# A change to a kernel

A Trainium2 kernel in raw Bass. Each change is traced through the code before it is run; then its result is given, and at the end why.

## The inputs

From the reference program:

~~~python
D_MODEL = 1024
BATCH = 1
SEQ = 256
DEPTH = 2
MIX_WIDTH = D_MODEL
RWKV_WIDTH = MIX_WIDTH // 2
HEAD_SIZE = 64
RWKV_HEADS = RWKV_WIDTH // HEAD_SIZE
DECAY_LORA = 64
AAA_LORA = 64
MV_LORA = 32
GATE_LORA = 128
RWKV_COLS = 3 * RWKV_WIDTH + DECAY_LORA + AAA_LORA + GATE_LORA
POOL_WIDTH = MIX_WIDTH - RWKV_WIDTH
POOL_WINDOWS = (2, 4, 8, 16)
POOL_GROUP = POOL_WIDTH // len(POOL_WINDOWS)
IN_COLS = RWKV_COLS + POOL_WIDTH
GN_EPS = 64e-5
NORM_EPS = 1e-6
N_KEYS = 128
N_EXPERTS = N_KEYS * N_KEYS
PEER_HEADS = 8
PEER_QDIM = 256
PEER_HALF = PEER_QDIM // 2
PEER_TOPK = 16
TOK_BLOCK = 128
N_A_LAYERS = DEPTH // 2
N_B_LAYERS = DEPTH - N_A_LAYERS
D_RNN = D_MODEL
LRU_HEADS = 4
LRU_BLOCK = D_RNN // LRU_HEADS
CONV_WIDTH = 4
LRU_C = 8.0
MLA_HEADS = 16
QK_NOPE = 64
QK_ROPE = 32
V_HEAD = 64
Q_LORA = 384
KV_LORA = 256
ROPE_THETA = 10000.0
Q_BLOCK = 128
ATTN_SCALE = 1.0 / math.sqrt(QK_NOPE + QK_ROPE)
N_EXPERTS_2 = N_KEYS * N_KEYS
PEER_HALF_2 = PEER_QDIM // 2
def setup_inputs(seed=0):
    out = dict(first_inputs(seed))
    for name, value in second_inputs(seed + 1).items():
        if name != "x":
            out[name + "_2"] = value
    return out
def setup_inputs(seed=0):
    import zlib
    import numpy as np
    out = dict(_drawn_inputs(seed))
    spreads = {}
    factors = {'ln1_g': 4.77,
     'w_up': 5.05,
     'a0': 3.014,
     'a_up': 3.254,
     'vres_down': 5.455,
     'vres_mu': 6.845,
     'vres_v0': 5.183,
     'vres_up': 5.301,
     'k_k': 43.416,
     'k_a': 4.692,
     'r_k': 3.383,
     'lnx_g': 23.485,
     'lnx_b': 21.514,
     'pool_scale': 5.471,
     'ln2_g': 3.833,
     'lnf_g': 3.636,
     'norm_mix_g_2': 2.712,
     'norm_ffn_g_2': 3.09,
     'lru_ba_2': 8.0,
     'lru_bx_2': 5.598,
     'kv_ada_b_2': 5.929,
     'kv_norm_g_2': 8.0,
     'mla_kv_latent_g_2': 7.328,
     'mla_q_latent_g_2': 8.0,
     'final_g_2': 7.761}
    for name, (base, spread) in spreads.items():
        noise = np.random.default_rng([zlib.crc32(name.encode()), seed]).standard_normal(out[name].shape)
        drawn = base * np.exp(spread * noise) if base else spread * noise
        out[name] = __import__('jax').numpy.asarray(drawn.astype(out[name].dtype))
    for name, factor in factors.items():
        out[name] = (out[name] * factor).astype(out[name].dtype)
    return out
~~~

## The kernel

This version passes the check below. Parts that the changes do not touch are left out, as marked.

~~~python
from contextlib import ExitStack, contextmanager
import numpy as np
import concourse.bass as bass
from concourse import mybir
F32 = mybir.dt.float32
F32R = mybir.dt.float32r
U32 = mybir.dt.uint32
I32 = mybir.dt.int32
ALU = mybir.AluOpType
ACT = mybir.ActivationFunctionType
AX = mybir.AxisListType
P = 128
T = 256
D = 1024
DC = D // P
TT = T // P
# ... lines 17 to 22 left out
KEYS = 128
EXPERTS = KEYS * KEYS
# ... lines 25 to 31 left out
LOWEST = -3.0e38
RAW = 4
SPL = 2
# ... lines 35 to 58 left out
SEGS = {}
# ... lines 60 to 63 left out
def _plan():
    n = w = 0
    for l in range(4):
# ... lines 67 to 72 left out
        for name, count in mix + [(f"q{l}", 16)]:
            SEGS[name] = (n, count, "w", w)
            n, w = n + count, w + count
        SEGS[f"u{l}"] = (n, KEYS, "u", l)
        n += KEYS
# ... lines 78 to 80 left out
        SEGS[f"v{l}"] = (n, KEYS, "v", l)
        n += KEYS
    return w
NW = _plan()
TAKEN = {}
_e = 0
for _name in SEGS:
    TAKEN[_name] = _e
    if _name[0] != "v":
        _e += SEGS[_name][1]
TURNED = [6, 12, 18, 26]
FOLD_ORDER = [[], [0, 1, 2, 3, 4, 5], [0, 1, 2, 3, 4, 5], [6, 7, 0, 1, 2, 3, 4, 5]]
LATE_AT = 2 * G4 * T + 4 * (T + 16) + 15 * T
LRU_LATE = 8216
FOLD_AT = [[], [None, 2048, LATE_AT, LATE_AT + 1024, LATE_AT + 2048, None],
           [None, 2048, LRU_LATE, LRU_LATE + 1024, LRU_LATE + 2048, None], [None, 2048, 3072, 4096, 14080, 15104, 16128, 17152]]
FOLD_STEPS = (3, 5, 7, 9, 11, 13, 14, 15)
# ... lines 98 to 105 stand in the diff
EB = 4
POOL_FROM, POOL_TO = 2, 4
GATE_BANKS = [4, 6]
GROUPS = T // 8
LRU_BANKS = [2, 4, 6, 2]
POOL_BANKS = [6, 7, 2, 3]
NCONST = 14
PRODUCTS = []
# ... lines 114 to 124 left out
def in_loops(eng, name, a, b, body):
    tiles_in_loops(eng, SEGS[name][0] + a, b - a, lambda n, j, k, i: body(n, j, k + a, i))
# ... lines 127 to 140 left out
class Seen:
# ... lines 142 to 157 left out
    def link(self, ins, sem=None):
        sem = sem or self.chain_sem
        ins.then_inc(sem, 1)
        self(sem)
    @contextmanager
    def loop(self, turns, per):
# ... lines 164 to 168 left out
        assert got == per, (got, per)
# ... lines 170 to 172 left out
def build(nc, x_in_dram, w_tiles, u_tiles, v_tiles, params, consts, lora, lru_w, mla_w, mla_uv, keys_t, pool_inv,
          positions, out):
    with ExitStack() as ctx:
# ... lines 176 to 179 left out
        arena = sb("arena", [P, KEYS * T])
        raw = sb("raw", [P, RAW, D])
        t_hi = sb("t_hi", [P, SPL, D], F32R)
        t_lo = sb("t_lo", [P, SPL, D], F32R)
# ... lines 184 to 192 left out
        acc = sb("acc", [P, D])
# ... lines 194 to 203 left out
        def carve(spec):
            at, got = 0, {}
            for name, shape in spec:
                size = int(np.prod(shape))
                v = arena[:, at:at + size]
# ... lines 209 to 213 left out
            assert at <= KEYS * T, at
            return got
        act_at = arena[:, :].rearrange("p (b q e t) -> p b q e t", b=KEYS // EB, e=EB, t=4)
        act_quads = arena[:, :].rearrange("p (b q x) -> p b q x", b=KEYS // EB, x=4 * EB)
        def act_slot(k, i):
            if i is None:
                return act_at[:, k // EB, :, k % EB, :]
            return act_at[:, bass.ds(i + k // EB, 1), :, k % EB, :].rearrange("p b q t -> p (b q) t")
# ... lines 222 to 227 left out
        rk = carve([("A", quad), ("B", quad), ("zp", (4, T + 16)), ("rw", (15, T)), ("late", (3, D)), ("dec", quad),
                    ("d1", quad), ("Pinv", quad), ("Pprev", quad), ("kk", quad), ("kp", quad), ("tmp", quad),
                    ("Pc", quad), ("a", quad), ("gate", quad), ("K", quad), ("R", quad), ("bonus", quad), ("y", quad),
# ... lines 231 to 242 left out
        assert at_end + 3 * 512 <= KEYS * T
        free = [a + 512 * k for a, n in free for k in range(n)]
        pair_blocks = [arena[:, a:a + 512].rearrange("p (j g k) -> p j g k", j=2, g=G4) for a in free]
        lr = carve([("w", (DC, T)), ("gate", (DC, T)), ("rp", (DC, T + 3)), ("xc", (DC, T)), ("late", (3, D)),
                    ("rg", (DC, T)), ("ig", (DC, T)), ("a", (DC, T)), ("tau", (DC, T)), ("sq", (DC, T)),
                    ("hs", (DC, T)), ("wts", (32, P)), ("sp", (5, DC))])
        assert LRU_LATE == 3 * DC * T + DC * (T + 3)
        ml = carve([("w", (DC, T)), ("ck", (2, T)), ("krz", (2, T)), ("cq", (3, T)), ("uq", (48, P)),
                    ("uk", (16, P)), ("uv", (2, D)), ("late", (4, D)), ("kn", (DC, T)), ("kr", (T,)), ("qn", (DC, T)),
                    ("qr", (4, T)), ("cos", (T,)), ("sin", (T,)), ("ang", (T,)), ("v", (TT, D)), ("mbias", (TT, T)),
                    ("s", (2, 2, TT, T)), ("pT", (2, TT, T)), ("posi", (T,)), ("posf", (T,)), ("posq", (TT,)),
                    ("posqi", (TT,)), ("st", (4, 8)), ("sq", (3, T)), ("rinv", (T,))])
        ml["tmp"] = ml["s"][:, 0].rearrange("p h q t -> p (h q) t")
        ml["qs"] = ml["pT"].rearrange("p h q t -> p (h q) t")
        def ml_at(name):
            return {"uq": DC * T + 7 * T}[name]
        choice = [("s2", (P,)), ("cand", (HEADS, 256)), ("c2", (256,)), ("eq", (HEADS // 2, TOPK, TOPK)),
                  ("val", (16, TOPK)), ("idx", (16, TOPK)), ("idf", (16, TOPK)), ("cs", (HEADS, TOPK)),
                  ("ci", (HEADS, TOPK)), ("hat", (2, HEADS, TOPK)), ("hatu", (2, HEADS, TOPK)),
# ... lines 262 to 270 stand in the diff
        oh1 = sb("oh1", [P, 2, 4, P])
        by_row = sb("by_row", [P, 2 * TT])
        eps = sb("eps", [P, 1])
        root_of_row, rinv_of_row = by_row[:, 0:TT], by_row[:, TT:2 * TT]
        oh2 = sb("oh2", [P, 2, 4, P])
        fold_bufs = [v[:, :, :, :].rearrange("p a q k -> p (a q k)") for v in (oh1, oh2)]
        quad_buf = lambda n: rk[n].rearrange("p g t -> p (g t)")
        flat_of = lambda a: arena[:, a:a + D]
        dve_bufs = [rk["late"][:, 1, :], rk["late"][:, 2, :], flat_of(at_pa), flat_of(at_pa + 4 * (T + 16))]
        first_accs = [quad_buf("a"), quad_buf("gate"), fold_bufs[1], fold_bufs[0], acc[:, :],
                      rk["late"][:, 0, :]]
        def late_acc(l, turn, i=None):
            a = FOLD_AT[l][turn]
            if a is None:
                return acc[:, :]
            return arena[:, a:a + D] if i is None else arena[:, bass.ds(i * D + a, D)]
# ... lines 287 to 289 left out
                c[name] = pair_blocks.pop(0)
        for c in pair_at:
            c.update(U0=c["Z"], RpT=c["XTa"])
        states = pair_blocks.pop(0)
        def chunks_of(src, k):
            return src[:, :, k * 2 * CH:(k + 1) * 2 * CH].rearrange("p g (j t) -> p j g t", j=2)
        for k, c in enumerate(pair_at):
            c.update(A=chunks_of(rk["A"], k), B=chunks_of(rk["B"], k), K=chunks_of(rk["K"], k),
# ... lines 298 to 306 stand in the diff
        loaded = [sem(f"loaded{k}") for k in range(RAW)]
        hi_done = sem("hi_done")
        lo_done = sem("lo_done")
        tile_used = sem("tile_used")
        taken = sem("taken")
        par_in = sem("par_in")
        x_in = sem("x_in")
        small_in = sem("small_in")
# ... lines 315 to 414 left out
        ones_in = sem("ones_in")
        act_up = sem("act_up")
        sel_ready = sem("sel_ready")
# ... lines 418 to 423 left out
        gated = sem("gated")
# ... lines 425 to 432 left out
        def _(sp):
# ... lines 434 to 440 left out
            for name, (first, count, source, s0) in SEGS.items():
                def load(n, j, k, i, name=name, source=source, s0=s0):
                    if i is None and n < RAW:
                        sp.wait_ge(folded, FIRST - RAW + n + 1)
                    elif i is None and name == "out0" and n - RAW < SEGS[name][0]:
                        sp.wait_ge(late0_folded, n - SEGS[name][0] + 16 - RAW + 1)
# ... lines 447 to 451 left out
                    elif source == "u":
                        src = u_tiles[bass.ds(s0 * KEYS + k, 1)].rearrange("a p n -> p (a n)")
# ... lines 454 to 488 left out
        def _(pool):
            seen = Seen(pool, chains["pool"])
            def fetch_late(l):
                first, count = ADA[l]
                pool.wait_ge(gated, T // 8 * l)
                for t in range(count):
                    if t >= 2:
                        pool.wait_ge(late_folded, FOLDS_BEFORE[l] + t - 1)
                    tile = 8 * FOLD_ORDER[l][t // 8] + t % 8
                    pool.dma_start(fold_bufs[t % 2], w_tiles[first + tile]).then_inc(ada_in[t % 2], 16)
# ... lines 499 to 505 stand in the diff
                    for q in range(POOL_FROM, POOL_TO):
                        t = 8 * m + q
                        ins = pool.tensor_scalar(hot_cols[m % 2][:, q, :], iota, sel[:, 1, t:t + 1], sel[:, 2, t:t + 1],
                                                 ALU.is_equal, ALU.mult)
                    ins.then_inc(pooled, 1)
            for l in range(4):
                if l:
                    if l == 2:
# ... lines 514 to 527 left out
                else:
                    pool.dma_start(ml["posi"].bitcast(I32), positions[0:1, :].broadcast_to([P, T])).then_inc(pos_in, 16)
                    for tt in range(TT):
# ... lines 531 to 533 left out
                    pool.dma_start(arena[:, a:a + 64 * P].rearrange("p (m k) -> p m k", k=P), mla_w).then_inc(small_in, 16)
                    pool.dma_start(ml["uv"], mla_uv).then_inc(small_in, 16)
                pool.wait_ge(h_split, DC * HSPLIT[f"ffn{l}"])
                pool.dma_start(tk["keys"], keys_t[l]).then_inc(keys_in, 16)
# ... lines 538 to 541 left out
        def _(act):
            seen = Seen(act, chains["act"])
            def upper(n, j, i, name):
                early = (FIRST if name == "in0" else FIRST + 16) // RAW
                turn = (j // RAW + 1 + early) if i is None else i + (j // RAW + 1 + early)
                act.wait_ge(loaded[j % RAW], turn * 16)
                if j >= SPL:
                    act.wait_ge(tile_used, n - SPL + 1)
                act.copy(t_hi[:, j % SPL, :], raw[:, j % RAW, :]).then_inc(hi_done, 1)
            def ahead(name):
                first = SEGS[name][0]
                upper(first, first, None, name)
                upper(first + 1, first + 1, None, name)
            def uppers_and_squares(name, then):
                first, count = SEGS[name][:2]
                for k in range(2, count):
                    upper(first + k, first + k, None, name)
                    if k >= 3:
                        act.wait_ge(taken, TAKEN[name] + k - 2)
                        square_of(k - 3)
                upper(first + count, first + count, None, then)
                for c in range(count - 3, count):
                    act.wait_ge(taken, TAKEN[name] + c + 1)
                    square_of(c)
            def project(name, take_out, then=None):
                first, count = SEGS[name][:2]
                def step(n, j, k, i):
                    upper(n, j, i, name)
                    take_out(k, j % 2).then_inc(taken, 1)
                tiles_in_loops(act, first + 2, count - 2, step)
                for k in (count - 2, count - 1):
                    act.wait_ge(tile_used, first + k + 1)
                    take_out(k, (first + k) % 2).then_inc(taken, 1)
                    if then:
                        upper(first + k + 2, first + k + 2, None, then)
# ... lines 577 to 595 left out
            def rwkv(l):
                rw, name = rk["rw"], f"in{l}"
                first, count = SEGS[name][:2]
                got, s = TAKEN[name], 2 + l
                quarter = lambda bank, g: ps[:, bank + g // 2, (g % 2) * T:(g % 2 + 1) * T]
                k_k, k_a = pcol(f"k_k{l}"), pcol(f"k_a{l}")
                def beside(p):
                    if p + s == 1:
                        act.wait_ge(taken, got + 1)
                        act.activation(rw[0:64, 12, :], rw[0:64, 12, :], ACT.Tanh).then_inc(lora_in, 1)
                    if p + s == 2:
                        act.wait_ge(taken, got + 2)
                        act.activation(rw[:, 13, :], rw[:, 13, :], ACT.Sigmoid).then_inc(lora_in, 1)
                    if 1 <= p <= 4:
                        g = p - 1
                        act.wait_ge(taken, got + s + p)
# ... lines 612 to 650 left out
                    elif p in (11, 12):
                        for g in (2 * p - 22, 2 * p - 21):
                            ins = act.copy(rk["gate"][:, g, :], quarter(6, g))
# ... lines 654 to 656 left out
                for k in range(count):
                    n, m = first + k, IN_ORDER[l][k]
                    if k + 2 < count:
                        upper(n + 2, n + 2, None, name)
                    act.wait_ge(tile_used, n + 1)
                    if 14 <= m < 18:
                        act.wait_ge(taken, got + k)
                        act.copy(rk["zp"][:, m - 14, 16:], ps[:, n % 2, 0:T]).then_inc(taken, 1)
# ... lines 665 to 697 left out
            def lru():
                first, count = SEGS["lin"][:2]
                got = TAKEN["lin"]
                rg, ig, tau, a, sq, sp = (lr[n] for n in ("rg", "ig", "tau", "a", "sq", "sp"))
                def sigmoids(h):
                    seen(gates_mm)
                    for c in (2 * h, 2 * h + 1):
                        for gate, to, bias in ((0, rg, "ba"), (1, ig, "bx")):
                            ins = act.activation(to[:, c, :], ps[:, LRU_BANKS[h] + gate, (c % 2) * T:(c % 2 + 1) * T],
# ... lines 707 to 729 left out
                for k in range(count):
                    n = first + k
                    if k + 2 < count:
                        upper(n + 2, n + 2, None, "lin")
                    act.wait_ge(tile_used, n + 1)
                    to = lr["rp"][:, k, 3:] if k < 8 else lr["gate"][:, k - 8, :]
                    act.copy(to, ps[:, n % 2, 0:T]).then_inc(taken, 1)
# ... lines 737 to 762 left out
                act.wait_ge(taken, got + 16)
                for c in range(DC):
                    act.activation(lr["gate"][:, c, :], lr["gate"][:, c, :], ACT.Gelu).then_inc(gelu_out, 1)
                ahead("lout")
                split_upper(mix_ready)
            def attention():
# ... lines 769 to 775 left out
                def exps(h):
                    seen(sc_ready)
                    s, st = ml["s"][:, (h // 2) % 2, h % 2], ml["st"][:, h % 4]
                    for q in range(TT):
# ... lines 780 to 791 left out
                first = SEGS["dq"][0]
                for k in range(3):
                    if k == 0:
                        upper(first + 2, first + 2, None, "dq")
                    act.wait_ge(tile_used, first + k + 1)
                    act.copy(ml["cq"][:, k, :], ps[:, (first + k) % 2, 0:T]).then_inc(taken, 1)
# ... lines 798 to 827 left out
            def modulate_for(which, then):
                first = SEGS[then][0]
# ... lines 830 to 839 left out
                elif which.startswith("ffn"):
                    norm()
                    upper(first + 1, first + 1, None, then)
# ... lines 843 to 854 left out
            def distances(l, m):
                act.wait_ge(sel_ready, TT * (l + 1))
                if m >= 2:
                    act.wait_ge(gates_t, GROUPS * l + m - 1)
                for q in range(4):
                    t = 8 * m + 4 + q
                    ins = act.activation(hot_cols[m % 2][:, 4 + q, :], iota, ACT.Abs, bias=sel[:, 1, t:t + 1], scale=-1.0)
                ins.then_inc(away_done, 1)
            def weights(l, m):
                act.wait_ge(away_done, GROUPS * l + m + 1)
                for q in range(4):
                    t = 8 * m + 4 + q
                    ins = act.activation(hot_cols[m % 2][:, 4 + q, :], hot_cols[m % 2][:, 4 + q, :], ACT.Relu,
                                         bias=sel[:, 2, t:t + 1], scale=minus_w[:, 4 * m + q:4 * m + q + 1])
                ins.then_inc(weighted, 1)
# ... lines 870 to 887 stand in the diff
                    for b in range(4):
                        seen(score_mm)
                        act.copy(tk["sc"][:, tt, 4 * b:4 * b + 4, :].rearrange("p a k -> p (a k)"),
                                 ps[:, 2 + b, :]).then_inc(score_out, 1)
                name = f"u{l}"
# ... lines 893 to 899 stand in the diff
                        act.activation(tk["e"][:, 2], tk["e"][:, 2], ACT.Exp).then_inc(sm_exp, 1)
                    if k == SC_SLOT + 2:
                        seen(ranked)
# ... lines 903 to 916 stand in the diff
                def step(n, j, k, i):
                    upper(n, j, i, name)
                    upper_gated(j - first + 1, i, j + 1)
                upper_gated(0, None, first)
                upper_gated(1, None, first + 1)
                tiles_in_loops(act, first + 1, KEYS - 2, step)
                upper(first + KEYS - 1, first + KEYS - 1, None, name)
                act.wait_ge(tile_used, first + KEYS)
                for tt in range(TT):
# ... lines 926 to 948 left out
        def _(dve):
# ... lines 950 to 952 left out
            def lower(n, j, name):
                dve.wait_ge(hi_done, n + 1)
                tts(t_lo[:, j % SPL, :], raw[:, j % RAW, :], t_hi[:, j % SPL, :].bitcast(F32),
                    ALU.subtract).then_inc(lo_done, 1)
            def ahead(name):
                first = SEGS[name][0]
                lower(first, first, name)
                lower(first + 1, first + 1, name)
            def lowers(name):
                first, count = SEGS[name][:2]
                tiles_in_loops(dve, first + 2, count - 2, lambda n, j, k, i: lower(n, j, name))
            def at(k):
                return bass.ds(k, 1) if not isinstance(k, int) else slice(k, k + 1)
            def add_products(name, gate, then):
                first, count = SEGS[name][:2]
                def take_out(k, b):
                    return stt(x[:, k, :], ps[:, b, 0:T], gate[:, k:k + 1], x[:, k, :], ALU.mult, ALU.add)
# ... lines 970 to 972 left out
                for k in range(2, count):
                    lower(first + k, first + k, name)
                    take_out(k - 2, (first + k) % 2).then_inc(taken, 1)
                    if k >= 5:
                        link(add_square(k - 4))
                for k in (count - 2, count - 1):
                    dve.wait_ge(tile_used, first + k + 1)
                    take_out(k, (first + k) % 2).then_inc(taken, 1)
                    if k == count - 2:
                        lower(first + count, first + count, then)
                        link(add_square(4))
                        add_square(5).then_inc(squares_added, 1)
                dve.wait_ge(taken, TAKEN[name] + count)
# ... lines 986 to 994 left out
            def fold_first(a, b):
                for k in range(a, b):
                    dve.wait_ge(loaded[k % RAW], 16 * (k // RAW + 1))
                    g, kc = divmod(k, 8)
# ... lines 999 to 1003 left out
            def first_norm():
# ... lines 1005 to 1009 left out
                lower(SEGS["in0"][0], SEGS["in0"][0], "in0")
# ... lines 1011 to 1014 left out
                lower(SEGS["in0"][0] + 1, SEGS["in0"][0] + 1, "in0")
            def fold_late0(count):
                for _ in range(count):
                    t = len(late0)
                    late0.append(t)
                    g, kc = divmod(t, 8)
                    place = FIRST + SEGS["in0"][1] + t
# ... lines 1022 to 1028 left out
            def fold_mid(t):
                dve.wait_ge(mid_in[t % 4], 16 * (t // 4 + 1))
                g, kc = divmod(t, 8)
# ... lines 1032 to 1064 left out
            def norm(g, scale, shift, then, begun=False):
                first = SEGS[then][0]
# ... lines 1067 to 1069 left out
                elif not begun:
                    lower(first, first, then)
# ... lines 1072 to 1076 left out
                if then != "dq":
                    lower(first + 1, first + 1, then)
# ... lines 1079 to 1082 left out
            def rwkv(l):
# ... lines 1084 to 1087 left out
                first, count = SEGS[name][:2]
# ... lines 1089 to 1101 left out
                def beside(p):
# ... lines 1103 to 1108 left out
                    elif p == 6:
                        seen(kp_in)
                        dve.wait_ge(taken, TAKEN[name] + s + 4)
                        link(tts(kp, kp, k_in, ALU.mult))
                    elif p == 7:
                        dve.wait_ge(taken, TAKEN[name] + s + 6)
                        reach(0)
                        reach(1)
                    elif p == 8:
                        dve.wait_ge(taken, TAKEN[name] + s + 8)
# ... lines 1119 to 1136 left out
                    elif p == 14:
                        tts(rk["B"], rk["B"], Pinv, ALU.mult)
                        if l:
                            seen(vres_out)
                            dve.wait_ge(taken, TAKEN[name] + s + 12)
# ... lines 1142 to 1147 left out
                for k in range(count):
                    n, m = first + k, IN_ORDER[l][k]
                    if k + 2 < count:
                        lower(n + 2, n + 2, name)
                    if k == 1:
                        dve.memset(rk["zp"][:, :, 0:16], 0.0)
                    if not 14 <= m < 18:
                        m = min(m, 14)
                        seen(zm_done)
                        stt(rw[:, m, 1:], ps[:, n % 2, 0:T - 1], mu[:, m:m + 1], rw[:, m, 1:], ALU.mult, ALU.add)\
                            .then_inc(taken, 1)
# ... lines 1159 to 1161 left out
                dve.wait_ge(taken, TAKEN[name] + count)
# ... lines 1163 to 1271 left out
                for g in range(G4):
                    tts(wide[:, g, :], y[:, g, :], rk["gate"][:, g, :], ALU.mult).then_inc(mix_ready, 1)
# ... lines 1274 to 1280 left out
            def lru():
                rp, xc, ig, tau, sp = (lr[n] for n in ("rp", "xc", "ig", "tau", "sp"))
                first, count = SEGS["lin"][:2]
                got = TAKEN["lin"]
                w = lambda k, c: pcol("conv_w")[:, 8 * k + c:8 * k + c + 1]
                def conv(c):
                    dve.wait_ge(taken, got + c + 1)
# ... lines 1288 to 1315 left out
                for k in range(count):
                    n = first + k
                    if k + 2 < count:
                        lower(n + 2, n + 2, "lin")
# ... lines 1320 to 1334 left out
                for c in range(DC):
                    seen(gelu_out)
                    tts(wide[:, c, :], lr["gate"][:, c, :], lr["hs"][:, c, :], ALU.mult).then_inc(mix_ready, 1)
                modulation(2, [2, 3, 4, 5], 4, 6)
                split_lower()
            def attention():
                posf, ang, cos, sin, tmp = ml["posf"], ml["ang"], ml["cos"], ml["sin"], ml["tmp"]
                first = SEGS["dkv"][0]
# ... lines 1343 to 1366 left out
                lower(first + 2, first + 2, "dkv")
# ... lines 1368 to 1370 left out
                for tt in range(TT):
# ... lines 1372 to 1375 left out
                lower(first + 3, first + 3, "dkv")
                norm(pcol("mix_g3"), mods[:, 8:16], mods[:, 0:8], "dq")
                first = SEGS["dq"][0]
                dve.wait_ge(taken, TAKEN["dkv"] + 4)
                squares_of("ck", 2)
                lower(first + 2, first + 2, "dq")
# ... lines 1382 to 1385 left out
                dve.wait_ge(taken, TAKEN["dq"] + 3)
# ... lines 1387 to 1413 left out
                def weights(h):
                    s, st = ml["s"][:, (h // 2) % 2, h % 2], ml["st"][:, h % 4]
                    seen(exp_done)
                    link(dve.reciprocal(st[:, 6:8], st[:, 2:4]))
                    for q in range(TT):
                        ins = ts(s[:, q, :], s[:, q, :], st[:, 6 + q:7 + q], None, ALU.mult)
                    ins.then_inc(p_ready, 1)
# ... lines 1421 to 1425 left out
                for j in range(AH // 2):
                    weights(2 * j)
                    weights(2 * j + 1)
# ... lines 1429 to 1435 left out
            def first8(src, other, val, idx):
                link(dve.max(val[:, 0:8], src))
                dve.max_index(idx[:, 0:8], val[:, 0:8], src)
                return dve.match_replace(other, val[:, 0:8], src, LOWEST)
            def next8(other, val, idx):
                link(dve.max(val[:, 8:16], other))
                return dve.max_index(idx[:, 8:16], val[:, 8:16], other)
            val, idx, idf, cs, ci = tk["val"], tk["idx"].bitcast(U32), tk["idf"], tk["cs"], tk["ci"].bitcast(U32)
            hat, hatu, e, eq = tk["hat"], tk["hatu"].bitcast(U32), tk["e"], tk["eq"]
# ... lines 1445 to 1447 left out
            def pair_sums(part):
                h = slice(4 * part, 4 * part + 4)
                return tts(tk["cand"][:, h].rearrange("p h (i j) -> p h i j", i=TOPK),
# ... lines 1451 to 1460 left out
            def choose(l):
                name = f"u{l}"
                first = SEGS[name][0]
# ... lines 1464 to 1469 left out
                for tt in range(TT):
                    for k in range(STEPS):
                        lower(first + STEPS * tt + k, first + STEPS * tt + k, name)
                        if k < PAIRS:
                            if k % 4 == 0:
                                seen(score_out)
                            src = tk["sc"][:, tt, k, :]
                            link(first8(src, tk["s2"], val[:, k, :], idx[:, k, :]))
                            link(next8(tk["s2"], val[:, k, :], idx[:, k, :]), *([ranked] if tt and k == 15 else []))
                            if tt and k == 4:
                                sel_out(0)
                        elif k < RANK_PAIRS:
                            if k == PAIRS:
# ... lines 1483 to 1491 stand in the diff
                            ts(hatu[:, 0], ci, 4, None, ALU.logical_shift_right)
                            link(ts(hatu[:, 1], ci, TOPK - 1, None, ALU.bitwise_and))
                            link(cp(hat, hatu))
                        elif k < CHOSEN:
                            part, step = divmod(k - LOOK_UP, 3)
                            link(look_up(part // 2, part % 2, step))
                        else:
                            seen(sm_exp)
                            link(dve.tensor_reduce(tk["den"][:, 0, :], e[:, 2], AX.X, ALU.add))
                            link(dve.reciprocal(tk["den"][:, 1, :], tk["den"][:, 0, :]))
                            tts(e[:, 2], e[:, 2], tk["den"][:, 1, :].unsqueeze(2).broadcast_to([P, HEADS, TOPK]),
                                ALU.mult).then_inc(chosen, 1)
                a = TT * STEPS
                for k in range(a, a + 4):
                    lower(first + k, first + k, name)
                sel_out(1)
            def gates(l):
                name = f"u{l}"
                first = SEGS[name][0]
                def rows(m):
                    return tts(hot_rows(l, m), iota.unsqueeze(1).broadcast_to([P, 8, P]),
                               sel[:, 0, 8 * m:8 * m + 8].unsqueeze(2).broadcast_to([P, 8, P]),
                               ALU.is_equal).then_inc(hot, 1)
                def columns(m):
                    if m >= 2:
                        dve.wait_ge(gates_t, GROUPS * l + m - 1)
                    for q in range(POOL_FROM):
                        t = 8 * m + q
# ... lines 1520 to 1536 stand in the diff
                        columns(0)
# ... lines 1538 to 1560 stand in the diff
                g2 = mods[:, 40:48]
                def lower_gated(k, s, i, j):
                    dve.wait_ge(wah, k + (1 + KEYS * l))
                    tts(by_quads(wa_lo[:, j % 4, :]), act_slot(s, i), by_quads(wa_hi[:, j % 4, :].bitcast(F32)),
                        ALU.subtract).then_inc(wal, 1)
                def step(n, j, k, i):
                    if j > first:
                        lower(n, j, name)
                    lower_gated(k + 1, j - first + 1, i, j + 1)
                lower_gated(0, 0, None, first)
                if l == 3:
                    step(first, first, 0, None)
                    tiles_in_loops(dve, first + 1, KEYS - 2, lambda n, j, k, i: step(n, j, k + 1, i))
                else:
# ... lines 1575 to 1587 left out
                    if groups == 6:
# ... lines 1589 to 1594 left out
                        tiles_in_loops(dve, first + 112, KEYS - 1 - 112, lambda n, j, k, i: step(n, j, k + 112, i))
                    else:
# ... lines 1597 to 1599 left out
                        steps(112, KEYS - 1 - 112, 7, None)
                lower(first + KEYS - 1, first + KEYS - 1, name)
                dve.wait_ge(tile_used, first + KEYS)
                for tt in range(TT):
# ... lines 1604 to 1647 left out
        def _(pe):
            seen = Seen(pe, None)
            mm = pe.matmul
            def products(name, a=0, b=None, fresh=False):
                first, count = SEGS[name][:2]
                def step(n, j, k, i, fresh=False):
                    pe.wait_ge(lo_done if fresh else hi_done, n + 1)
                    if not (TAKEN[name] == 0 and i is None and k < 2):
                        pe.wait_ge(taken, k + (TAKEN[name] - 1))
                    o = ps[:, j % 2, 0:T]
                    hi = t_hi[:, j % SPL, :].rearrange("p (c m) -> p c m", c=DC)
                    lo = t_lo[:, j % SPL, :].rearrange("p (c m) -> p c m", c=DC)
                    for c in range(DC):
                        if fresh:
                            seen(h_split)
                        mm(o, hi[:, c, :], h_hi[:, c, :], start=(c == 0), stop=False)
                        mm(o, hi[:, c, :], h_lo[:, c, :], start=False, stop=False)
                        if fresh:
                            ins = mm(o, lo[:, c, :], h_hi[:, c, :], start=False, stop=(c == DC - 1))
                    if not fresh:
                        pe.wait_ge(lo_done, n + 1)
                        for c in range(DC):
                            ins = mm(o, lo[:, c, :], h_hi[:, c, :], start=False, stop=(c == DC - 1))
                    ins.then_inc(tile_used, 1)
                if fresh and TAKEN[name] == 0:
                    step(first, first, 0, None, True)
                    step(first + 1, first + 1, 1, None)
                    a = 2
                elif fresh:
                    step(first, first, 0, None, True)
                    a = 1
                in_loops(pe, name, a, b or count, step)
# ... lines 1680 to 1687 left out
            def row_squares(c, bank=2):
                seen(squares)
                for tt in range(TT):
# ... lines 1691 to 1694 left out
            def spread_rows():
                seen(rinv_rows)
                for tt in range(TT):
# ... lines 1698 to 1700 left out
            def squares_of_out(name):
                seen(squares_added)
                for c in (0, 6, 7):
                    if c:
                        pe.wait_ge(squares, DC * NORMS_BEFORE[name] + c + 1)
                    for tt in range(TT):
# ... lines 1707 to 1720 left out
            def by_token(src, bank):
                for g in range(G4):
                    for tt in range(TT):
# ... lines 1724 to 1727 left out
            def by_head(src, bank):
                wide_of = src.rearrange("p g t -> p (g t)").rearrange("p (a c) -> p a c", c=P)
                for g in range(G4):
                    for tt in range(TT):
# ... lines 1732 to 1734 left out
            def rwkv(l):
                rw, lw, name, s = rk["rw"], rk["lora"], f"in{l}", 2 + l
                products(name, 0, s + 2, fresh=True)
# ... lines 1738 to 1745 left out
                products(name, s + 2, s + 5)
# ... lines 1747 to 1752 left out
                products(name, s + 5, s + 6)
# ... lines 1754 to 1756 left out
                products(name, s + 6, s + 11)
                seen(kk_inv)
                by_head(rk["y"], 4).then_inc(kk_wide, 1)
                products(name, s + 11, s + 13)
# ... lines 1761 to 1766 left out
                products(name, s + 13)
# ... lines 1768 to 1772 left out
                pe.wait_ge(taken, TAKEN[name] + SEGS[name][1])
# ... lines 1774 to 1854 left out
                for n in range(NCH):
                    k, j = divmod(n, 2)
# ... lines 1857 to 1890 left out
            def lru():
                def head_gates(h):
# ... lines 1893 to 1895 left out
                    for gate in range(2):
                        for jt in range(2):
                            for ic in range(2):
                                ins = mm(ps[:, LRU_BANKS[h] + gate, jt * T:(jt + 1) * T],
                                         lr["wts"][:, ((gate * 4 + h) * 2 + ic) * 2 + jt, :], lr["xc"][:, 2 * h + ic, :],
                                         start=(ic == 0), stop=(ic == 1))
                    ins.then_inc(gates_mm, 1)
                products("lin", 0, 4, fresh=True)
                pe.wait_ge(small_in, SMALL["mix2"])
                head_gates(0)
                products("lin", 4, 6)
                head_gates(1)
                products("lin", 6, 8)
                head_gates(2)
                products("lin", 8, 10)
                head_gates(3)
                products("lin", 10)
                pe.wait_ge(gates_out, 2)
                late_sums(2, AT_TAIL, 6, 4)
            def attention():
# ... lines 1916 to 1926 left out
                def values_up(n, bank, free):
                    pe.wait_ge(kv_out, free)
                    kt, half = divmod(n, 2)
# ... lines 1930 to 1933 left out
                def scores(j):
# ... lines 1935 to 1938 left out
                    for q in range(TT):
# ... lines 1940 to 1948 left out
                def turn_weights(h):
# ... lines 1950 to 1952 left out
                    for kt in range(TT):
                        for q in range(TT):
# ... lines 1955 to 1957 left out
                def attend(j):
# ... lines 1959 to 1961 left out
                    for kt in range(TT):
# ... lines 1963 to 1967 left out
                products("dkv", 0, 1, fresh=True)
                late_sums(3, AT_TAIL, IN_NORM[3], 5)
                products("dkv", 1)
                late_sums(3, 4, 6, 3)
                products("dq", 0, 1, fresh=True)
                latent_squares(2)
                products("dq", 1)
# ... lines 1975 to 2004 left out
            def peer(l):
                products(f"q{l}", fresh=True)
                pe.wait_ge(keys_in, 16 * (l + 1))
                pe.wait_ge(taken, TAKEN[f"q{l}"] + 16)
                for tt in range(TT):
                    for b in range(4):
                        if tt:
                            seen(score_out)
                        for k in range(4):
                            hp = 4 * b + k
                            ins = mm(ps[:, 2 + b, k * P:(k + 1) * P], tk["q"][:, hp, tt * P:(tt + 1) * P],
                                     tk["keys"][:, hp, :], start=True, stop=True)
                        ins.then_inc(score_mm, 1)
                seen.skip(score_out, 4)
                marks = [(STEPS * tt + CHOSEN + 2, tt) for tt in range(TT)]
                a = 0
                for b, k in marks:
                    products(f"u{l}", a, b)
                    a = b
                    seen(chosen)
# ... lines 2025 to 2031 stand in the diff
                        pe.wait_ge(gated, GROUPS * l + m - 1)
                    for made, qs in ((hot, range(POOL_FROM)), (pooled, range(POOL_FROM, POOL_TO)),
                                     (weighted, range(POOL_TO, 8))):
                        seen(made)
                        for q in qs:
                            o = ps[:, GATE_BANKS[b] + q // 4, :].rearrange("p (e t) -> p e t", t=4)
# ... lines 2038 to 2048 stand in the diff
                    pe.wait_ge(wal, k + (1 + KEYS * l))
                    b = j % 4
                    one, last = (i is None and k == 0), (i is None and k == KEYS - 1)
                    parts = [(tt, half, slice(half * 512, (half + 1) * 512)) for tt in range(TT) for half in range(2)]
                    for tt, half, cols in parts:
                        mm(ps[:, 2 + 2 * tt + half, :], wa_hi[:, b, tt * P:(tt + 1) * P], t_hi[:, j % SPL, cols],
                           start=one, stop=False)
                    for tt, half, cols in parts:
                        mm(ps[:, 2 + 2 * tt + half, :], wa_lo[:, b, tt * P:(tt + 1) * P], t_hi[:, j % SPL, cols],
                           start=False, stop=False)
                    pe.wait_ge(lo_done, n + 1)
                    for tt, half, cols in parts:
                        ins = mm(ps[:, 2 + 2 * tt + half, :], wa_hi[:, b, tt * P:(tt + 1) * P], t_lo[:, j % SPL, cols],
                                 start=False, stop=last)
                    ins.then_inc(tile_used, 1)
                step(first, first, 0, None)
                if l < 3:
# ... lines 2066 to 2068 left out
                    tiles_in_loops(pe, first + BELOW, KEYS - 1 - BELOW, lambda n, j, k, i: step(n, j, k + BELOW, i))
                    step(first + KEYS - 1, first + KEYS - 1, KEYS - 1, None)
                else:
                    tiles_in_loops(pe, first + 1, KEYS - 1, lambda n, j, k, i: step(n, j, k + 1, i))
# ... lines 2073 to 2075 left out
                for m in range(4):
# ... lines 2077 to 2082 left out
                    for c in range(2):
                        for tt in range(TT):
# ... lines 2085 to 2089 left out
            for l in range(4):
# ... lines 2091 to 2104 left out
                products(name, fresh=True)
# ... lines 2106 to 2135 left out
def _layout(i):
# ... lines 2137 to 2191 left out
    u = np.concatenate([np.asarray(i[n][l]).reshape(KEYS, KEYS, DC, P).transpose(1, 3, 2, 0).reshape(KEYS, P, D)
                        for n in ("peer_u", "peer_u_2") for l in range(2)])
    v = np.concatenate([np.asarray(i[n]).reshape(2, KEYS, KEYS, D) for n in ("peer_v", "peer_v_2")])
# ... lines 2195 to 2212 left out
    keys = keys.reshape(4, 16, KEYS, P).transpose(0, 3, 1, 2)
# ... lines 2214 to 2231 left out
~~~

## The check

Each version is built for the chip and then run in the instruction-level simulator with its race detector on. The run must end, and the outputs must be finite and agree with the reference within bounds. A version can fail by a data race, a semaphore race, a deadlock, NaN or inf, wrong values, a read of memory that it has not written, or a refusal by the build. The simulator fills memory that was never written with NaN and refuses most reads of bytes that still belong to an earlier tile. The race detector takes semaphore waits and drains, with what follows from them, as order. Queue order serves between TensorE's matmuls and transposes, except in the row-tile case below; on another engine it does not order a compute instruction's write after an earlier compute instruction's read, whatever the distance. It also counts as data races, when nothing orders them, two engines on one PSUM bank and 32-partition quadrant, reads included; two matmuls from different row tiles of one tiling mode into one bank and quadrant; and two Pool instructions in which different Q7 cores both read or both write the same 16 partitions, the cores being counted from each operand's start partition. A wait on an engine's compute instruction covers its earlier compute instructions. Most reads of SBUF or PSUM bytes last written under another tensor's name are refused, padding included.

## Change 1, to the kernel above

~~~diff
--- before.py
+++ after.py
@@ -98,8 +98,9 @@
 BELOW = 64
 AT_TAIL, IN_NORM = 2, [0, 2, 2, 4]
 FOLDS_BEFORE = [0, 0, 48, 96, 160]
-RANK_KEYS, PAIRS, RANK_PAIRS, SOFT, LOOK_UP, CHOSEN = 0, 16, 18, 34, 35, 47
-STEPS = 48
+RANK_KEYS, PAIRS, RANK_PAIRS, SOFT, LOOK_UP, CHOSEN = 0, 16, 18, 30, 31, 43
+STEPS = 44
+LATE = TT * STEPS + 7
 SMALL = {"mix0": 64, "mix1": 128, "mix2": 144, "mix3": 176}
 NORMS_BEFORE = {"out0": 1, "out1": 3, "lout": 6, "wo": 8}
 HSPLIT = {"ffn0": 3, "ffn1": 6, "ffn2": 9, "ffn3": 13, "wo": 11}
@@ -262,9 +263,7 @@
                   ("e", (3, HEADS, TOPK)), ("den", (2, HEADS))]
         TK_SLOT = (KEYS - -(-sum(int(np.prod(shape)) for _, shape in choice) // T)) // EB * EB
         SC_SLOT = TK_SLOT - TT * 16 * P // T
-        assert SC_SLOT > STEPS + PAIRS + 2 and TK_SLOT > TT * STEPS + 6
-        BOTH = KEYS - TK_SLOT
-        assert BOTH < GROUPS and BOTH % 2 == 0
+        assert SC_SLOT > STEPS + PAIRS + 2 and TK_SLOT > LATE > SC_SLOT + 2 and (LATE + 1) % EB == 0 and KEYS - LATE == GROUPS + 1
         tk = carve([("w", (DC, T)), ("keys", (16, P)), ("q", (16, T)), ("gap", (SC_SLOT * T - 8192,)),
                     ("sc", (TT, 16, P)), *choice])
         sum_sb = carve([("gap", (24 * D,)), ("sum", (TT, D))])["sum"]
@@ -298,9 +297,7 @@
                      R=chunks_of(rk["R"], k), V=chunks_of(rk["rw"][:, 8:12, :], k))
         wa_hi, wa_lo = h_hi, h_lo
         def hot_rows(l, m):
-            if m < BOTH or m % 2 == 0:
-                return acc[:, :].rearrange("p (q k) -> p q k", q=8)
-            return t_lo[:, (SEGS[f"u{l}"][0] + 1) % SPL, :].rearrange("p (q k) -> p q k", q=8)
+            return acc[:, :].rearrange("p (q k) -> p q k", q=8)
         hot_cols = [v[:, :, :, :].rearrange("p a q k -> p (a q) k") for v in (oh1, oh2)]
         def pair_bank(bank):
             return ps[:, bank, :].rearrange("p (j g k) -> p j g k", j=2, g=G4)
@@ -499,7 +496,8 @@
             def middle_hots(l):
                 n = T // 8
                 pool.wait_ge(sel_ready, TT * (l + 1))
-                pool.memset(arena[:, TK_SLOT * T:KEYS * T], 1.0).then_inc(ones_in, 1)
+                pool.memset(act_slot(LATE, None), 1.0)
+                pool.memset(arena[:, (LATE + 1) * T:KEYS * T], 1.0).then_inc(ones_in, 1)
                 for m in range(n):
                     if m >= 2:
                         pool.wait_ge(gates_t, n * l + m - 1)
@@ -870,18 +868,19 @@
             def tiles_and_hots(l):
                 name = f"u{l}"
                 first = SEGS[name][0]
-                for k in range(TK_SLOT, KEYS):
+                below = SEGS[f"v{l}"][0]
+                for k in range(LATE, KEYS):
                     b = (first + k) % 2
                     if k + 2 < KEYS:
                         upper(first + k + 2, first + k + 2, None, name)
+                    elif k + 2 == KEYS:
+                        upper(below, below, None, f"v{l}")
                     else:
                         act.wait_ge(tile_used, first + k + 1)
                     act.activation(ps[:, b, 0:T], ps[:, b, 0:T], ACT.Gelu).then_inc(act_up, 1)
-                    distances(l, k - TK_SLOT + 1)
-                    weights(l, k - TK_SLOT + 1)
-                for m in range(BOTH + 1, GROUPS):
-                    distances(l, m)
-                    weights(l, m)
+                    if k - LATE + 1 < GROUPS:
+                        distances(l, k - LATE + 1)
+                        weights(l, k - LATE + 1)
             def peer(l):
                 project(f"q{l}", lambda k, b: act.copy(tk["q"][:, at(k), :], ps[:, b:b + 1, 0:T]), f"u{l}")
                 for tt in range(TT):
@@ -893,7 +892,7 @@
                 first = SEGS[name][0]
                 def gelu(k, i, b):
                     act.activation(act_slot(k, i), by_quads(ps[:, b, 0:T]), ACT.Gelu).then_inc(taken, 1)
-                for k in range(2, TK_SLOT + 2):
+                for k in range(2, LATE + 2):
                     upper(first + k, first + k, None, name)
                     if k in (SOFT + 3, STEPS + SOFT + 3):
                         seen(sm_in)
@@ -903,14 +902,13 @@
                     gelu(k - 2, None, (first + k) % 2)
                     if k in (SOFT + 2, STEPS + SOFT + 2):
                         act.preload_act_table(ACT.Exp)
-                    if k == TK_SLOT - 1:
+                    if k == LATE - 1:
                         distances(l, 0)
-                    elif k == TK_SLOT:
+                    elif k == LATE:
                         weights(l, 0)
                 tiles_and_hots(l)
                 name = f"v{l}"
                 first = SEGS[name][0]
-                upper(first, first, None, name)
                 act.wait_ge(gated, GROUPS * (l + 1))
                 def upper_gated(k, i, j):
                     act.copy(by_quads(wa_hi[:, j % 4, :]), act_slot(k, i)).then_inc(wah, 1)
@@ -1483,9 +1481,17 @@
                                 link(cp(idf, idx))
                             link(pair_sums(k - PAIRS))
                         elif k < SOFT:
-                            h, second = divmod(k - RANK_PAIRS, 2)
-                            link(next8(tk["c2"], cs[:, h, :], ci[:, h, :]) if second
-                                 else first8(tk["cand"][:, h, :], tk["c2"], cs[:, h, :], ci[:, h, :]))
+                            h, third = 2 * ((k - RANK_PAIRS) // 3), (k - RANK_PAIRS) % 3
+                            other = tk["cand"][:, h + 1, :]
+                            if third == 0:
+                                link(first8(tk["cand"][:, h, :], tk["c2"], cs[:, h, :], ci[:, h, :]))
+                            elif third == 1:
+                                next8(tk["c2"], cs[:, h, :], ci[:, h, :])
+                                link(dve.max(cs[:, h + 1, 0:8], other))
+                                dve.max_index(ci[:, h + 1, 0:8], cs[:, h + 1, 0:8], other)
+                            else:
+                                link(dve.match_replace(tk["c2"], cs[:, h + 1, 0:8], other, LOWEST))
+                                link(next8(tk["c2"], cs[:, h + 1, :], ci[:, h + 1, :]))
                         elif k == SOFT:
                             tts(e[:, 2], cs, cs[:, :, 0:1].broadcast_to([P, HEADS, TOPK]), ALU.subtract)\
                                 .then_inc(sm_in, 1)
@@ -1520,17 +1526,17 @@
                         ts(hot_cols[m % 2][:, q, :], iota, sel[:, 1, t:t + 1], sel[:, 2, t:t + 1], ALU.is_equal, ALU.mult)
                 def activated(k):
                     b = (first + k) % 2
-                    dve.wait_ge(act_up, BOTH * l + k - TK_SLOT + 1)
-                    dve.wait_ge(gated, GROUPS * l + k - TK_SLOT)
+                    dve.wait_ge(act_up, (KEYS - LATE) * l + k - LATE + 1)
+                    dve.wait_ge(gated, GROUPS * l + k - LATE)
                     tts(act_slot(k, None), by_quads(ps[:, b, 0:T]), act_slot(k, None), ALU.mult).then_inc(taken, 1)
                 def gate(m):
                     dve.wait_ge(gates_t, GROUPS * l + m + 1)
-                    dve.wait_ge(taken, TAKEN[name] + min(TK_SLOT + m + 1, KEYS))
+                    dve.wait_ge(taken, TAKEN[name] + LATE + m + 1)
                     view = act_quads[:, :, 2 * m:2 * m + 2, :].rearrange("p b q x -> p q b x")
                     bank = GATE_BANKS[m % 2]
                     tts(view, ps[:, bank:bank + 2, :].rearrange("p q (b x) -> p q b x", x=4 * EB),
                         view, ALU.mult).then_inc(gated, 1)
-                for k in range(TT * STEPS + 4, TK_SLOT + 2):
+                for k in range(TT * STEPS + 4, LATE + 2):
                     lower(first + k, first + k, name)
                     if k == TT * STEPS + 4:
                         dve.wait_ge(sel_ready, TT * (l + 1))
@@ -1538,23 +1544,20 @@
                     elif k == TT * STEPS + 5:
                         rows(0)
                 dve.wait_ge(ones_in, l + 1)
-                for k in range(TK_SLOT, KEYS):
-                    m = k - TK_SLOT
-                    columns(m + 1)
+                for k in range(LATE, KEYS - 1):
+                    m = k - LATE
+                    if m + 1 < GROUPS:
+                        columns(m + 1)
                     if k + 2 < KEYS:
                         lower(first + k + 2, first + k + 2, name)
+                    else:
+                        lower(SEGS[f"v{l}"][0], SEGS[f"v{l}"][0], f"v{l}")
                     activated(k)
                     dve.wait_ge(gates_t, GROUPS * l + m + 1)
-                    rows(m + 1)
+                    if m + 1 < GROUPS:
+                        rows(m + 1)
                     gate(m)
-                dve.wait_ge(tile_used, first + KEYS)
-                for m in range(BOTH, GROUPS):
-                    if m + 1 < GROUPS:
-                        columns(m + 1)
-                        rows(m + 1)
-                    else:
-                        lower(SEGS[f"v{l}"][0], SEGS[f"v{l}"][0], f"v{l}")
-                    gate(m)
+                activated(KEYS - 1)
             def experts_out(l):
                 name = f"v{l}"
                 first = SEGS[name][0]
@@ -2025,7 +2028,7 @@
                     for w in range(3):
                         ins = pe.transpose(ps[:, 6 + k, w * P:(w + 1) * P], tk["e"][:, w].rearrange("p h k -> p (h k)"), ident)
                     ins.then_inc(chosen_t, 1)
-                products(f"u{l}", a, TK_SLOT)
+                products(f"u{l}", a, LATE)
                 def gate(m):
                     b = m % 2
                     if m >= 2:
@@ -2038,11 +2041,10 @@
                             ins = mm(o[:, :, q % 4], hot_rows(l, m)[:, q, :].bitcast(F32),
                                      hot_cols[b][:, q, :], start=True, stop=True)
                     ins.then_inc(gates_t, 1)
-                for m in range(BOTH):
-                    products(f"u{l}", TK_SLOT + m, TK_SLOT + m + 1)
+                for m in range(GROUPS):
+                    products(f"u{l}", LATE + m, LATE + m + 1)
                     gate(m)
-                for m in range(BOTH, GROUPS):
-                    gate(m)
+                products(f"u{l}", KEYS - 1, KEYS)
                 first = SEGS[f"v{l}"][0]
                 def step(n, j, k, i):
                     pe.wait_ge(hi_done, n + 1)
~~~

### Trace

1. The hunks in order.
 - Constants: SOFT/LOOK_UP/CHOSEN become 30/31/43, STEPS becomes 44, LATE is added.
 - Asserts: BOTH goes and LATE is checked.
 - `hot_rows`: only `acc`, no longer `t_lo`.
 - Pool: two memsets of ones, for slot LATE and for slots from LATE+1, with `ones_in`.
 - ACT `tiles_and_hots`: tiles LATE..127, upper of v's first tile, `act_up`, distances and weights.
 - ACT `peer`: gelu up to slot LATE-1, and the later upper of v's first tile is removed.
 - DVE `choose`: two heads ranked in three steps, on `cand`, `c2`, `cs`, `ci`.
 - DVE `gates`: new counts on `act_up`, `gated`, `taken`, and one loop.
 - PE: `products` and `gate` alternate 32 times, then tile 127.

2. Numbers. `choice` sums to 128+2048+256+1024+3·256+2·128+2·256+384+16 = 5392 words, or 22 slots. 128-22 = 106, rounded down to 104, is TK_SLOT. SC_SLOT = 104-16 = 88. LATE = 88+7 = 95. The assert: 88 > 62, 104 > 95 > 90, 96 % 4 = 0, 128-95 = 33 = 32+1. It holds. There is no new allocation.

3. Ranking runs over k = 18..29, giving h = 0, 2, 4, 6 with thirds 0, 1, 2, so all eight heads are covered. Is `c2` overwritten too early? In third 1, `next8` ends with an unlinked `max_index` that reads `c2`. Third 2 then writes `c2` with `match_replace`. Between them stands `link(dve.max(cs[:, h + 1, 0:8], other))`, whose wait covers earlier DVE instructions. That link also orders the `cs` values before `max_index` and `match_replace` read them. Third 2 links `match_replace` before `next8` reads `c2`, and links `next8` before the next third 0 rewrites it. The last step, k = 29, has third 2 and is linked, so `cs` and `ci` are settled at SOFT = 30. The Trainium skill's VectorE page warns that DRAIN does not make a same-engine read after write safe; these links supply the waits.

4. Look-up: k = 31..42 gives twelve steps, parts 0..3. k = 43 is the softmax division. ACT takes `sm_in` at 33 and 77, after DVE steps 30 and 74. The PE marks are 45 and 89, after `chosen` at tiles 43 and 87. Tile 88 is lowered in a..a+3 = 88..91. `sel_out(0)` at tile 48 needs only the transposes after tile 44. `sel_out(1)` comes after lower(91). That needs tile 89 used, and PE reaches tile 89 after the second transposes. No cycle.

5. Which bytes do the new ones cover? Slot 95 is the fourth element group of block 23. The second memset covers words 24576..32767, which include `sc` of tt = 1 and all of `choice`. DVE read `sc` at tiles 44..59, long before `sel_out(1)`. The Pool wait on `sel_ready` at 2(l+1) protects the choice bytes. The lines that increment `sel_ready` are left out. The printed position of `sel_out(1)` puts all `sc` reads before it. ACT writes slots 92..94 in the same block but in other element groups. ACT slots 88..94 begin at k = 90, where `seen(ranked)` stands. The memsets are disjoint and start at the same partition. `ones_in` sits on the later one and covers the first. DVE waits on it before any `activated` or `gate`. Closed.

6. Counts. ACT gelu increments `taken` 95 times (slots 0..94), and `activated` adds 33, giving 128. `act_up` rises by KEYS-LATE = 33 per layer, matching its wait base. `gated` rises by 32 per layer. `gate(0)` waits for `taken` TAKEN+96, `gate(15)` for +111, `gate(31)` for +127, each met by `activated(95+m)` just before. Could ACT and DVE increments swap? `activated(95)` waits for `act_up`, which ACT issues after its last gelu increment, so they are ordered.

7. Values. Each slot from 95 starts at 1 and is multiplied once by its activation and once by every gate. Slot 127 takes all 32 gates and then `activated(127)`, which waits for `gated` at 32(l+1). `activated(k)` waits for `gated` at k-95, so the read of the preceding gate's result is ordered. Multiplication gives the same product in either order up to rounding.

8. Progress, m = 0: PE does tile 95, which DVE lowered in the loop to 96. ACT `weights(0)` comes at k = 95 of the gelu loop, `columns(0)` at 92, `rows(0)` at 93. m = 15: PE tile 110 needs `taken` 109, which is `activated(108)` of trip 13, and its lower is also in trip 13. PE gate(15) waits for `gated` 14, the 14th gate, gate(13). `rows(15)` and `columns(15)` come in trip 14, and `weights(15)` at ACT k = 109. m = 31: tile 126 and gate(31) use rows, columns and weights of trip 30. Tile 127 then needs `taken` 126, which is `activated(125)` in trip 30, and its lower is in trip 30 (k = 125). No wait looks forward.

9. `acc` is now single. `rows(m + 1)` follows `dve.wait_ge(gates_t, GROUPS * l + m + 1)`, so PE has finished `gate(m)`. `columns(m + 1)` waits for `gates_t` m before reusing the parity buffer. ACT and Pool hold the same wait. Hot totals are 32 rows, 32 pooled, 32 weighted (distances 0, then 1..31 at k = 95..125).

10. v's first tile. ACT `upper(below)` at k = 126 waits for `tile_used` first+127, so tile 126, of the same parity, is consumed. DVE lowers it in the same trip after `hi_done`. The removed ACT upper leaves exactly one. v's second tile waits for u's tile 127.

11. Does `upper_gated(0)` overwrite `h_hi` while PE reads it for tile 127, now issued after `gate(31)`? `wa_hi` is `h_hi`, and `gated` at 32(l+1) alone would not cover it. At k = 127, ACT takes the else branch, `act.wait_ge(tile_used, first + k + 1)`, which covers all PE reads of u. DVE writes `wa_lo` after `wah`, behind that wait. Closed.

12. Who orders slot 127's `activated` before its readers, since `gated` no longer does? The initial copies touch only slots 0 and 1. Later ACT copies follow `tile_used` of v tiles, which follow `wal`, issued by DVE after `activated(127)`. The chain reaches slot 127.

13. PSUM. u uses banks 0/1, gates 4..7. v writes 2..5 only after `wal`, behind all gate reads. Tile 127's bank 0 or 1 is not touched by v's steps. The ACT rewrite in place precedes the DVE read through `act_up`, and PE's reuse follows `taken`.

14. No fault is found. The riskiest new access is the reuse of `h_hi` after the late tile 127, closed by ACT's `tile_used` wait. The remaining doubt is in left-out lines around `sel_out` and the SP loads. The forecast is a pass.

Verdict before the run: it passes the check (chance of passing: 85 in 100).

### Result

The version passed the check. It also gave the right result on a Trainium2 chip.

## Why change 1 passed

A near version failed with a data race:

~~~text
RaceCondition: Single-core race (core 0)
WRITE(arena) without proper synchronization with prior op WRITE(arena) which is Pool instruction #10, but this WRITE is only synchronized with Pool instructions through #4.
Prior Instruction I-1062 :  PL Memset wait:S[sel_ready]>=2 out=[dt.float32@arena_set+24320:[[32768, 128], [1, 8448]]] mode=Const constant=1065353216  update:S[ones_in]++1
Current Instruction I-2554 : ACT Activation out=[dt.float32@arena_set+23552:[[32768, 128], [16, 64], [1, 4]]] in=[dt.float32@ps_set:[[4096, 128], [1, 256]], 0, 1, 0] func=ActivationFunctionType.Gelu  update:S[taken]++1
~~~

From that version to this one:

~~~diff
--- before.py
+++ after.py
@@ -264,5 +264,5 @@
         TK_SLOT = (KEYS - -(-sum(int(np.prod(shape)) for _, shape in choice) // T)) // EB * EB
         SC_SLOT = TK_SLOT - TT * 16 * P // T
-        assert SC_SLOT > STEPS + PAIRS + 2 and TK_SLOT > LATE > SC_SLOT + 2 and KEYS - LATE == GROUPS + 1
+        assert SC_SLOT > STEPS + PAIRS + 2 and TK_SLOT > LATE > SC_SLOT + 2 and (LATE + 1) % EB == 0 and KEYS - LATE == GROUPS + 1
         tk = carve([("w", (DC, T)), ("keys", (16, P)), ("q", (16, T)), ("gap", (SC_SLOT * T - 8192,)),
                     ("sc", (TT, 16, P)), *choice])
@@ -497,5 +497,6 @@
                 n = T // 8
                 pool.wait_ge(sel_ready, TT * (l + 1))
-                pool.memset(arena[:, LATE * T:KEYS * T], 1.0).then_inc(ones_in, 1)
+                pool.memset(act_slot(LATE, None), 1.0)
+                pool.memset(arena[:, (LATE + 1) * T:KEYS * T], 1.0).then_inc(ones_in, 1)
                 for m in range(n):
                     if m >= 2:
~~~

The easiest place to break is the fill of ones. `act_at` splits the arena as "(b q e t)", so the four slots of a block interleave: slot k occupies runs of 4 words, one every 16, across 1024 words.

The near version filled `arena[:, LATE * T:KEYS * T]`, from 95·256 = 24320 for 8448 words. That is the Pool Memset I-1062. ACT's Gelu I-2554 writes slot 92 from 23552, 64 runs at step 16, up to 24563. The last 16 runs lie inside the fill. ACT has no wait on `ones_in`, so nothing orders the two writes, as the message says. By the same layout, the first 48 runs of slot 95 (between 23564 and 24319) would have missed their ones; no run shows that separately.

Here `pool.memset(act_slot(LATE, None), 1.0)` fills only slot 95's runs. The contiguous fill starts at `(LATE + 1) * T` = 24576, a block boundary that `(LATE + 1) % EB == 0` asserts. ACT's slots 92 to 94 share no word with either memset. The kernel before the change began its fill at `TK_SLOT`, 104, already a multiple of `EB`.

The layout and the missing wait come from the code, and the overlap from the message.

The trace in hindsight. Step 5 decided it: slot 95 is the fourth element group of block 23, and ACT's 92 to 94 are other groups of the same block. Recounting gives 5392 words, `TK_SLOT` 104, `SC_SLOT` 88, and 95 + 33 = 128 increments of `taken`. One sentence of step 12 is false in a detail: the copy of slot 2 is a later ACT copy, but it follows `upper(first + 1)`, whose wait is `tile_used` at v's `first`, which is met before any v tile is used. Only the copies from slot 3 on follow v tiles. The step's conclusion for slot 127 stands.

Step 14 ranks the reuse of `h_hi` as riskiest; the near run shows that the memset extent was a real hazard too, and step 5 closes it.

Step 5's `sel_ready` order rests partly on left-out lines. Step 10's value first+127 assumes that v's tiles follow u's directly, where planning lines are left out. The passing run raised no fault on `sel_out` or the SP loads, the doubts left open in step 14.

To carry over. When the first slot of a bulk fill moves, check whether slots are contiguous or interleaved in the buffer. If interleaved, a contiguous fill must start on a whole-block boundary, or it overlaps neighbouring slots that another engine writes without waiting for the fill.
